# A change to a kernel

A Trainium2 kernel in raw Bass. Each change is traced through the code before it is run; then its result is given, and at the end why.

## The inputs

From the reference program:

~~~python
D_MODEL = 1024
BATCH = 1
SEQ = 1024
DEPTH = 1
CHUNK = 64
Q_BLOCK = 128
PLE_DIM = 256
DEEPNORM_ALPHA = (2 * DEPTH) ** 0.25
DEEPNORM_BETA = (8 * DEPTH) ** -0.25
LN_EPS = 1e-5
RMS_EPS = 1e-6
MIX_WIDTH = D_MODEL
HEAD_DIM = 64
POOL_WIDTH = MIX_WIDTH // 4
POOL_GROUPS = 4
POOL_GROUP_DIM = POOL_WIDTH // POOL_GROUPS
POOL_WINDOWS = (2, 4, 8, 16)
SSD_WIDTH = 3 * MIX_WIDTH // 8
SSD_HEADS = SSD_WIDTH // HEAD_DIM
SSD_GROUPS = 2
SSD_STATE = 128
SSD_CONV = 4
SSD_XBC_WIDTH = SSD_WIDTH + 2 * SSD_GROUPS * SSD_STATE
SB_WIDTH = MIX_WIDTH - POOL_WIDTH - SSD_WIDTH
SB_HEADS = SB_WIDTH // HEAD_DIM
COL_POOL = 0
COL_Z = COL_POOL + POOL_WIDTH
COL_XBC = COL_Z + SSD_WIDTH
COL_DT = COL_XBC + SSD_XBC_WIDTH
COL_Q = COL_DT + SSD_HEADS
COL_K = COL_Q + SB_WIDTH
COL_V = COL_K + SB_WIDTH
IN_COLS = COL_V + SB_WIDTH
D_FF = ((8 * D_MODEL // 3 + 255) // 256) * 256
FFN_CONV = 3
kernel_name = 'hybrid_pool_ssd_stickbreak_deepnorm_trunk'
_drawn_inputs = setup_inputs
def setup_inputs(seed: int = 0) -> dict:
    key = jax.random.key(seed)
    ks = jax.random.split(key, 26)
    def nrm(k, shape, scale):
        return jax.random.normal(k, shape, jnp.float32) * scale
    dt0 = jnp.exp(jax.random.uniform(ks[6], (DEPTH, SSD_HEADS), jnp.float32, np.log(1e-3), np.log(1e-1)))
    return {
        'x': nrm(ks[0], (BATCH, SEQ, D_MODEL), 1.0),
        'p': nrm(ks[1], (DEPTH, BATCH, SEQ, PLE_DIM), 1.0),
        'w_in': nrm(ks[2], (DEPTH, D_MODEL, IN_COLS), D_MODEL ** -0.5),
        'pool_w': nrm(ks[3], (DEPTH, POOL_GROUPS, POOL_GROUP_DIM, POOL_GROUP_DIM), POOL_GROUP_DIM ** -0.5),
        'pool_scale': 1.0 + nrm(ks[4], (DEPTH, POOL_WIDTH), 0.1),
        'ssd_conv_w': nrm(ks[5], (DEPTH, SSD_CONV, SSD_XBC_WIDTH), SSD_CONV ** -0.5),
        'ssd_conv_b': nrm(ks[7], (DEPTH, SSD_XBC_WIDTH), 0.01),
        'ssd_dt_bias': dt0 + jnp.log(-jnp.expm1(-dt0)),
        'ssd_a_log': jnp.log(jax.random.uniform(ks[8], (DEPTH, SSD_HEADS), jnp.float32, 1.0, 16.0)),
        'ssd_d': 1.0 + nrm(ks[9], (DEPTH, SSD_HEADS), 0.1),
        'ssd_norm_w': 1.0 + nrm(ks[10], (DEPTH, SSD_WIDTH), 0.05),
        'w_out': nrm(ks[11], (DEPTH, MIX_WIDTH, D_MODEL), MIX_WIDTH ** -0.5 * DEEPNORM_BETA),
        'ln1_g': 1.0 + nrm(ks[12], (DEPTH, D_MODEL), 0.05),
        'ln1_b': nrm(ks[13], (DEPTH, D_MODEL), 0.01),
        'ffn_w_up': nrm(ks[14], (DEPTH, D_MODEL, 2 * D_FF), D_MODEL ** -0.5),
        'ffn_conv_w': nrm(ks[15], (DEPTH, FFN_CONV, 2 * D_FF), FFN_CONV ** -0.5),
        'ffn_conv_b': nrm(ks[16], (DEPTH, 2 * D_FF), 0.01),
        'ffn_w_down': nrm(ks[17], (DEPTH, D_FF, D_MODEL), D_FF ** -0.5 * DEEPNORM_BETA),
        'ln2_g': 1.0 + nrm(ks[18], (DEPTH, D_MODEL), 0.05),
        'ln2_b': nrm(ks[19], (DEPTH, D_MODEL), 0.01),
        'ple_w_gate': nrm(ks[20], (DEPTH, D_MODEL, D_MODEL), D_MODEL ** -0.5),
        'ple_w_proj': nrm(ks[21], (DEPTH, PLE_DIM, D_MODEL), PLE_DIM ** -0.5 * DEEPNORM_BETA),
    }
def setup_inputs(seed=0):
    import zlib
    import numpy as np
    out = dict(_drawn_inputs(seed))
    spreads = {}
    factors = {'pool_scale': 2.836,
     'ssd_conv_b': 8.0,
     'ssd_d': 2.94,
     'ssd_norm_w': 3.986,
     'ln1_b': 5.434,
     'ffn_conv_b': 8.0,
     'ln2_b': 5.693}
    for name, (base, spread) in spreads.items():
        noise = np.random.default_rng([zlib.crc32(name.encode()), seed]).standard_normal(out[name].shape)
        drawn = base * np.exp(spread * noise) if base else spread * noise
        out[name] = __import__('jax').numpy.asarray(drawn.astype(out[name].dtype))
    for name, factor in factors.items():
        out[name] = (out[name] * factor).astype(out[name].dtype)
    return out
~~~

## The kernel

This version passes the check below. Parts that the changes do not touch are left out, as marked.

~~~python
from contextlib import ExitStack
import numpy as np
import concourse.bass as bass
from concourse import mybir
F32 = mybir.dt.float32
F32R = mybir.dt.float32r
I32 = mybir.dt.int32
SIGN = -2 ** 31
ALU = mybir.AluOpType
ACT = mybir.ActivationFunctionType
P = 128
D = 1024
S = 1024
HALF = 512
KT = D // P
MT = S // P
HEAD = 64
POOL_W = 256
SSD_W = 384
# ... lines 20 to 37 left out
COL_DT = COL_XBC + SSD_W + 4 * STATE
COL_Q = COL_DT + SSD_HEADS
COL_K = COL_Q + 384
COL_V = COL_K + 384
# ... lines 42 to 52 stand in the diff
FFN0 = len(UNITS)
UNITS += [("up", i) for i in range(4)]
UNIT = {u: n for n, u in enumerate(UNITS)}
RAWS = 2
RINGS = 3
RING_OF = {}
for _n, _u in enumerate(UNITS):
    if _u[0] in ("in", "gate", "up"):
        RING_OF[_n] = len(RING_OF)
# ... lines 62 to 67 left out
Z_AT = {PER_PAIR * g + t: MT * g + i for g in range(PAIRS) for i, t in enumerate(Z_TICKS)}
TURN_TICKS = (15, 16)
BANK_TASKS = sorted([(PER_PAIR * g + BLOCK_TICK[k] + 2 * k + 1 - kb, "weights", g, k, kb) for g in range(PAIRS)
                     for k in range(4) for kb in range(2 * k + 2)]
                    + [(PER_PAIR * g + t, "values", g + 1, h, 0) for g in range(PAIRS - 1)
                       for h, t in enumerate(TURN_TICKS)])
BANK_AT = {t[0]: i for i, t in enumerate(BANK_TASKS)}
# ... lines 75 to 80 left out
def z_block(n):
    return n // MT, MT - 1 - n % MT
def weight_column(b):
    return {7: 0, 6: 2048, 5: 3840, 4: 0, 3: 1280, 2: 2304, 1: 3072, 0: 3584}[b]
# ... lines 85 to 95 stand in the diff
    for h in range(2):
        pro.append(("turn", 0, h, p))
        p += 1
    by_step = []
    for g, window in enumerate(WINDOWS):
        pieces = []
        for i, name in enumerate(window):
# ... lines 103 to 109 left out
            if name == "C1":
                for hh in range(2):
                    pieces.append((("turn", PAIRS, hh, p), 0, 1))
                    p += 1
        cost = [1 if it[0] == "sums" else 2 if it[0] == "turn" else 4 if it[1] == "dt" else 6
# ... lines 115 to 128 left out
PROLOGUE, BY_STEP = projection_plan()
# ... lines 130 to 134 left out
for _s, _ps in enumerate(BY_STEP):
    for _it, _part, _parts in _ps:
        if _it[0] == "tile" and _it[2] == 0 and _part == 0:
            STARTS[IN_TILES.index(_it[1])] = _s
SPLIT_AT = {}
for _r in range(5, len(IN_TILES)):
    SPLIT_AT.setdefault(STARTS[_r - 2] + 1, []).append(_r)
def evacuated_at(*names):
    return 1 + max(s for s, d in enumerate(DONE_AT) for it in d if it[:2] in names)
# ... lines 144 to 148 left out
GATE_AT = [t[-1] + 1 for t in TAPS_AT]
for _name in H_TILES[7:10]:
    GATE_AT.append(max(evacuated_at(("tile", _name)) + 1, GATE_AT[-1] + 2))
MEAN_AT = [GATE_AT[5] + 3, GATE_AT[5] + 9]
# ... lines 153 to 158 stand in the diff
FULL = ([(o, 0) for o in OPERANDS] + [(d, 0) for d in (D0A, D1A, D0B, D1B)] + [(A22, 0)]
        + [(o, 1) for o in OPERANDS + (A22,)])
TAIL_OPS = ([(o, 0) for o in OPERANDS + (A22,)] + [(o, 1) for o in OPERANDS + (A22,)]
            + [(D0A, 0), (D1A, 0), (D0B, 1), (D1B, 1), (D0B, 0), (D1B, 0), (D0A, 1), (D1A, 1)])
TAIL_SLOT = {(D0A, 0): 0, (D1A, 0): 1, (D0B, 0): 2, (D1B, 0): 3, (D0A, 1): 4, (D1A, 1): 5}
PRODUCTS = {A11: 1, S1: 2, S2: 3, S3: 4, A12: 5, S4: 6, A22: 7}
LASTC = CHUNKS - 1
# ... lines 166 to 175 left out
BY_RING = {r: n for n, r in RING_OF.items()}
HI_ORDER = [(it[0], it[1], it[2]) for it in PROLOGUE + [i for d in DONE_AT for i in d]
# ... lines 178 to 192 left out
def build(nc, ctx, a, out):
# ... lines 194 to 202 left out
    def sem(name):
        return ctx.enter_context(nc.semaphore(name))
    raw = put("raw", [P, RAWS, D])
# ... lines 206 to 227 left out
    stage = over("x_stage", [P, KT, S], 0)
# ... lines 229 to 276 left out
    on = over("o_norm", [P, 4, D], 15)
    ps = ctx.enter_context(nc.psum_tensor("ps", [P, 8, HALF], F32))
    def two(i):
        return ps[:, 2 * i:2 * i + 2, :].rearrange("p b n -> p (b n)")
    def scores(hd):
        return two(1 + hd)
# ... lines 283 to 285 left out
    def table(name):
        return tab[:, TABLES.index(name), :]
    def param(name, i=0, n=1):
        c = PARAMS[name] + i
# ... lines 290 to 295 stand in the diff
    barrier = sem("barrier")
    p_full = sem("p_full")
    p_free = [sem("p_free%d" % i) for i in range(2)]
    qkv_hi = sem("qkv_hi")
# ... lines 300 to 324 left out
    y_norm, t_full, x1_done, x1_split = sem("y_norm"), sem("t_full"), sem("x1_done"), sem("x1_split")
    u_full, u_free, sig_done = sem("u_full"), sem("u_free"), sem("sig_done")
    t_made, t_hi, t_lo, n1_read = sem("t_made"), sem("t_hi"), sem("t_lo"), sem("n1_read")
# ... lines 328 to 339 left out
    def wait_evacuated(eng, p):
        eng.wait_ge(p_free[p % 2], p // 2 + 1)
    def bank_of(p):
        return ps[:, p if p < 4 else p % 2, :]
    def unit_place(n, lo):
        kind, i = UNITS[n]
        if kind == "x":
            return (xl if lo else xh)[:, i, :]
        if kind == "out":
            return (ol if lo else oh)[i][:, :]
        if kind == "p":
            return (pl if lo else ph)[:, i, :]
        if kind == "proj":
            return (pwl if lo else pwh)[:, i, :]
        return (wl if lo else wh)[:, RING_OF[n] % RINGS, :]
    def wait_ring_free(eng, n):
        if n not in RING_OF or RING_OF[n] < RINGS:
            return
        kind, i = UNITS[BY_RING[RING_OF[n] - RINGS]]
        if kind == "in":
            eng.wait_ge(p_full, PLACE[(IN_TILES[i], 1)] + 1)
        elif kind == "gate":
            eng.wait_ge(u_full, ple_item("gate", i) + 1)
# ... lines 363 to 382 stand in the diff
        s_ = TAIL_SLOT[(o, pp)] if c == LASTC and o not in PRODUCTS else (position(c, o, pp) + 4) % 6
        return (wl if lo else wh)[:, s_ // 2, s_ % 2 * HALF:(s_ % 2 + 1) * HALF]
    def op_raw(c, o, pp):
        if c == LASTC and pp and o not in PRODUCTS:
            return raw[:, raw_a if o in (D0A, D0B) else raw_b, (slice(0, HALF) if o in (D0A, D1A) else slice(HALF, D))]
        return {A11: raw[:, raw_a, 0:HALF], A12: raw[:, raw_a, HALF:D], A22: raw[:, raw_b, HALF:D],
                S1: t0[:, :], S3: t0[:, :], S2: t1, S4: t1,
                D0A: dn_raw[:, 0, :], D0B: dn_raw[:, 0, :], D1A: dn_raw[:, 1, :], D1B: dn_raw[:, 1, :]}[o]
    def wait_op_raw(eng, c, o, pp, it):
        pair = 2 * (c - 1) + pp
        if c == LASTC and pp and o not in PRODUCTS:
            r = raw_a if o in (D0A, D0B) else raw_b
            eng.wait_ge(raw_in[r], 16 * (loads_before[r] + 2 * LASTC + 1))
        elif o in (A11, A12):
            eng.wait_ge(raw_in[raw_a], 16 * (loads_before[raw_a] + pair + 1) + 32 * it)
        elif o == A22:
            eng.wait_ge(raw_in[raw_b], 16 * (loads_before[raw_b] + pair + 1) + 32 * it)
        elif o in (S1, S2, S3, S4):
# ... lines 401 to 403 left out
    def wait_op_place(eng, c, o, pp, it):
# ... lines 405 to 410 left out
        if c == 1 and q < 0:
            eng.wait_ge(u_full, 2 * KT + {0: 3, 1: 3, 2: 4, 3: 4, 4: 2, 5: 2}[q + 6])
# ... lines 413 to 419 left out
    def op_hi(c, o, pp, it=0):
        wait_op_raw(nc.scalar, c, o, pp, it)
        wait_op_place(nc.scalar, c, o, pp, it)
        nc.scalar.activation(op_place(c, o, pp, False), op_raw(c, o, pp), ACT.Copy).then_inc(op_hi_done, 1)
    def op_lo(c, o, pp, it=0):
        nc.vector.wait_ge(op_hi_done, lo_count(c, o, pp) + 18 * it)
        nc.vector.tensor_tensor(op_place(c, o, pp, True), op_raw(c, o, pp), op_place(c, o, pp, False).bitcast(F32),
                                ALU.subtract).then_inc(op_lo_done, 1)
# ... lines 428 to 436 left out
    def _(eng):
        def unit_source(n):
            kind, i = UNITS[n]
# ... lines 440 to 452 stand in the diff
        eng.dma_start(par[:, :], a["params"]).then_inc(const_in, 16)
        eng.dma_start(pool_w[:, :, :].rearrange("p t n -> p (t n)"), a["pool_w"]).then_inc(const_in, 16)
        for n in range(UNIT[("in", 2)], UNIT[("out", OUT_ORDER[-1])] + 1):
            load(n)
        eng.wait_ge(hg_done, 3)
        for m in range(MT):
# ... lines 459 to 461 left out
            if m == 0:
                load(UNIT[("gate", 0)])
                load(UNIT[("gate", 1)])
        for n in range(UNIT[("p", 0)], FFN0 + 4):
            load(n)
        def load_up(c, pp, r, it=0):
            i = 4 * c + 2 * pp + r
            eng.dma_start(raw[:, (raw_b if r else raw_a), :], a["u_up"][i + 4 * it]
                          ).then_inc(raw_in[raw_b if r else raw_a], 16)
        def load_down(c, o, it=0):
# ... lines 472 to 474 left out
        eng.wait_ge(split_done, FFN0 + 3)
        load_up(1, 0, 0)
        eng.wait_ge(split_done, FFN0 + 4)
# ... lines 478 to 497 left out
        for i, (o, r) in enumerate(((S4, raw_a), (A22, raw_b))):
            eng.wait_ge(op_lo_done, lo_count(LASTC, o, 1))
            eng.dma_start(raw[:, r, :], a["u_down"][2 * LASTC + i]).then_inc(raw_in[r], 16)
# ... lines 501 to 518 left out
    def _(eng):
# ... lines 520 to 524 left out
        def piece(it, part, parts):
            kind, name, h, p = it
            bank = bank_of(p)
            if part == 0 and p >= 4:
                wait_evacuated(eng, p - 2 if p >= 6 else p - 4)
            if kind == "tile":
                i = IN_TILES.index(name)
                n = UNIT[("in", i)]
                slot = RING_OF[n] % RINGS
                if part == 0 and h == 0:
                    eng.wait_ge(split_done, n + 1)
                for kt in range(part * KT // parts, (part + 1) * KT // parts):
                    c = slice(kt * P, (kt + 1) * P)
                    s_ = slice(h * HALF, (h + 1) * HALF)
                    if name == "dt":
                        mm(bank, wh[:, slot, c], xh[:, kt, s_], start=kt == 0, stop=False)
                        last = mm(bank, wh[:, slot, c], xl[:, kt, s_], start=False, stop=kt == KT - 1)
                    else:
                        last = three(bank, wh[:, slot, c], wl[:, slot, c], xh[:, kt, s_], xl[:, kt, s_],
                                     kt == 0, kt == KT - 1)
            elif kind == "turn":
                for hh_ in range(2):
                    wait_evacuated(eng, PLACE[(TURNED[name], hh_)])
                src = dtt if TURNED[name] == "dt" else vt[0]
                for j in range(4):
                    last = nc.tensor.transpose(bank[:, j * P:(j + 1) * P], src[:, (4 * h + j) * P:(4 * h + j + 1) * P],
                                               table("ident"))
            else:
                eng.wait_ge(dt_v, 2)
                mm(bank[:, 0:DTN], table("tri_le"), sm[:, 5, :], start=True, stop=True)
                last = mm(bank[:, 64:64 + DTN], table("ones"), sm[:, 5, :], start=True, stop=True)
            if part == parts - 1:
                last.then_inc(p_full, 1)
        def z_scores(n):
# ... lines 559 to 565 left out
            s_, qc = g % 2, slice(b * P, (b + 1) * P)
# ... lines 567 to 594 left out
        def values(i):
# ... lines 596 to 602 left out
                    wait_evacuated(eng, PLACE[("turn0", h)])
            for hd in range(2):
                c = slice(2 * hd * P + (P if first else 0), (2 * hd + 2) * P)
                last = mm(ps[:, 7, c], vn[g % 2][:, kb, :], un[:, c], start=first and hd == 0, stop=True,
# ... lines 607 to 628 stand in the diff
                turn_weights(BANK_AT[t])
            elif t in BANK_AT:
                turn_values(BANK_AT[t])
            for pc in (BY_STEP[t] if t < NTICK else []):
                piece(*pc)
        meet(eng, 1)
        def bank_pair(name):
# ... lines 636 to 638 left out
            elif before:
                eng.wait_ge(d_free[pair], before)
            return two(pair)
        def turn(dst, src):
# ... lines 643 to 646 left out
        def out_rows(m, kts):
# ... lines 648 to 652 left out
            for kt in kts:
                eng.wait_ge(split_done, UNIT[("out", kt)] + 1)
# ... lines 655 to 663 left out
        for name in TASKS:
# ... lines 665 to 721 left out
            elif kind == "po":
                for h in range(2):
                    s_ = slice(h * HALF, (h + 1) * HALF)
                    last = mm(dst[:, s_], pool_w[:, i, :], ht[:, 10 + i, s_], start=True, stop=True)
            elif kind == "rm":
                for j in range(3):
# ... lines 728 to 730 left out
                    for h in range(2):
                        s_ = slice(h * HALF, (h + 1) * HALF)
                        last = mm(dst[:, s_], table("rms_%d" % j), cv[:, 3 + j, s_], start=j == 0, stop=j == 2)
            elif kind == "sp":
                for h in range(2):
                    s_ = slice(h * HALF, (h + 1) * HALF)
                    if i == 0:
                        eng.wait_ge(rms_done, h + 1)
                    last = mm(dst[:, s_], table("from_last" if i else "from_first"), tmp[:, s_],
                              start=True, stop=True)
            last.then_inc(d_full, 1)
        for kt in OUT_ORDER[5:]:
# ... lines 743 to 746 left out
        def back(m):
# ... lines 748 to 750 left out
            dst = two(2 + m % 2)
            for kt in range(KT):
                last = turn(dst[:, kt * P:(kt + 1) * P], yn[:, m % 2, kt * P:(kt + 1) * P])
            last.then_inc(t_full, 1)
        for m in range(2, MT):
            eng.wait_ge(y_read, m - 1)
# ... lines 757 to 775 stand in the diff
            c = slice(j * P, (j + 1) * P)
            for h in range(2):
                s_ = slice(h * HALF, (h + 1) * HALF)
                for i in range(PLE_TILES):
                    last = three(dst[:, s_], pwh[:, i, c], pwl[:, i, c], ph[:, i, s_], pl[:, i, s_],
# ... lines 781 to 793 stand in the diff
            proj_item(j)
        for j in range(2, KT):
            if j == 2:
                eng.wait_ge(u_free, 1)
            else:
                eng.wait_ge(sig_done, j)
            gate_item(j)
            eng.wait_ge(u_free, 2 * j - 1)
            proj_item(j)
        def first_up(t):
            n = FFN0 + t
            dst, slot = up_row(t // 2, t % 2), RING_OF[n] % RINGS
            if t == 1:
                eng.wait_ge(sig_done, KT)
# ... lines 808 to 815 stand in the diff
            bank, t_h, t_l = {
                A11: (x, mh[:, 0:4, first], ml[:, 0:4, first]), S1: (x + 1, t1h, t1l), S2: (y + 1, t2h, t2l),
                S3: (y, mh[:, 0:4, second], ml[:, 0:4, second]), A12: (x, mh[:, 4:8, first], ml[:, 4:8, first]),
# ... lines 819 to 822 left out
            for kt in range(4):
                k = slice(kt * P, (kt + 1) * P)
# ... lines 825 to 829 left out
        def down(c, k, it=0):
            j, h = k // 2, k % 2
            s_, jc = slice(h * HALF, (h + 1) * HALF), slice(j % 4 * P, (j % 4 + 1) * P)
# ... lines 833 to 843 left out
        def last_down(q, jp, k):
            pp, i = divmod(k, 2)
            h_h, h_l = (h2h, h2l) if pp else (hh, hl)
            s_ = slice(q * QUARTER, (q + 1) * QUARTER)
# ... lines 848 to 857 left out
        def even(c, it=0):
# ... lines 859 to 872 left out
        def even_last(c, it=0):
            eng.wait_ge(combined, 10 * (c - 1) + 3 + 10 * it)
            product(c, A22, 0, it)
        def odd(c, it=0):
# ... lines 877 to 894 left out
        def chunk(c, it=0):
# ... lines 896 to 902 left out
        def turn_back(m, halves=(0, 1)):
# ... lines 904 to 949 left out
    def _(eng):
        act = nc.scalar.activation
        def evacuate(it):
            kind, name, h, p = it
            if kind == "sums":
                return
            eng.wait_ge(p_full, p + 1)
            bank = bank_of(p)
            s_ = slice(h * HALF, (h + 1) * HALF)
            if kind == "turn":
                dst = dtt[:, s_] if name == 3 else vn[0][:, 4 * h:4 * h + 4, :].rearrange("p m n -> p (m n)")
                act(dst, bank, ACT.Copy).then_inc(p_free[p % 2], 1)
            elif name in H_TILES:
                if name == "z2":
                    eng.wait_ge(dt_v, 1)
                if name in ("z0", "z1"):
                    eng.wait_ge(pooled, 2)
                if name in ("p0", "p1"):
                    eng.wait_ge(av_done, 2 * TASKS_A_PAIR)
                act(ht[:, H_TILES.index(name), s_], bank, ACT.Copy).then_inc(p_free[p % 2], 1)
            elif name in TURNED:
                g = TURNED.index(name)
                if name == "v2":
                    eng.wait_ge(av_done, TASKS_A_PAIR)
                dst = dtt if name == "dt" else vt[g % 2]
                act(dst[:, s_], bank, ACT.Copy).then_inc(p_free[p % 2], 1)
# ... lines 976 to 982 stand in the diff
        hi(UNIT[("in", 2)])
        for it in PROLOGUE[:4]:
# ... lines 985 to 991 stand in the diff
            keys = (b + 1) * P
            z = scores(hd)[:, 0:keys]
            if hd == 0:
# ... lines 995 to 997 left out
        def outputs(g, k):
            eng.wait_ge(av_done, TASKS_A_PAIR * g + sum(2 * j + 2 for j in range(k, 4)))
            q = slice(2 * k * P, (2 * k + 2) * P)
            act(sb[0:HEAD, g, q], ps[0:HEAD, 7, 0:2 * P], ACT.Copy)
            act(sb[HEAD:P, g, q], ps[HEAD:P, 7, 2 * P:4 * P], ACT.Copy).then_inc(o_out, 1)
        for n in range(NTICK + LAG):
            if n in BANK_AT:
                eng.wait_ge(wt_full, BANK_AT[n] + 1)
            if n in BANK_AT and n not in TASK_AT:
                _, _, g, h, _ = BANK_TASKS[BANK_AT[n]]
                act(vn[g % 2][:, 4 * h:4 * h + 4, :].rearrange("p m n -> p (m n)"), ps[:, 6, :],
                    ACT.Copy).then_inc(wt_out, 1)
            if n in TASK_AT:
                _, k, kb = AV_TASKS[TASK_AT[n]]
                c0 = P if kb == 2 * k + 1 else 0
                pair = lambda ap: ap.rearrange("p (h n) -> p h n", h=2)[:, :, c0:]
                act(pair(un[:, :]), pair(ps[:, 6, :]), ACT.Copy).then_inc(wt_out, 1)
            if n - 1 in TASK_AT and AV_TASKS[TASK_AT[n - 1]][2] == 0:
# ... lines 1016 to 1021 stand in the diff
                sticks(Z_AT[n - 1], 1)
            for it in (DONE_AT[n - 1] if 1 <= n <= NTICK else []):
                evacuate(it)
# ... lines 1025 to 1034 left out
            if n in MEAN_AT:
                i = MEAN_AT.index(n)
                eng.wait_ge(pool_sum, i + 1)
                for src, rows in ((pa, slice(0, HEAD)), (pb, slice(HEAD, P))):
# ... lines 1039 to 1067 left out
        for g in range(2):
            src, free = task("bt%d" % g)
            act(bn[:, g, :, :].rearrange("p m n -> p (m n)"), src, ACT.Copy).then_inc(free, 1)
# ... lines 1071 to 1083 left out
        for g in range(PAIRS):
            act(mh[:, 5 + g, :], sb[:, g, :], ACT.Copy).then_inc(mixh, 1)
        for g in range(2):
            src, free = task("cb%d" % g)
            act(cb[:, g, :], src, ACT.Copy).then_inc(free, 1)
# ... lines 1089 to 1094 left out
        for k in range(2):
            src, free = task("po%d" % k)
            act(mh[:, k, :], src, ACT.Copy, scale=param("pool_scale", k)).then_inc(mixh, 1)
# ... lines 1098 to 1105 left out
        for k, unit in enumerate(OUT_ORDER[5:]):
# ... lines 1107 to 1109 left out
            act(mh[:, 2 + i, :], cv[:, i, :], ACT.Copy).then_inc(mixh, 1)
# ... lines 1111 to 1131 left out
        for j in range(KT):
            item = ple_item("gate", j)
            eng.wait_ge(u_full, item + 1)
            if j >= 2:
                eng.wait_ge(u_free, 2 * j - 2)
            act(sig[:, j % 2, :], two(item % 2), ACT.Sigmoid).then_inc(sig_done, 1)
            if j < 4:
                eng.wait_ge(t_made, 4 * j + 1)
                act(t1h[:, j, :], t0[:, :], ACT.Copy).then_inc(t_hi, 1)
# ... lines 1141 to 1143 left out
        def tap(c, pp, r, it=0):
            t = 2 * pp + r
            if c == 0:
                eng.wait_ge(u_full, 2 * KT + t + 1)
# ... lines 1148 to 1154 left out
        def silu(c, pp, it=0):
            eng.wait_ge(row_done, 4 * c + 2 * pp + 1 + 4 * it)
            act(cf[:, 0, :], cf[:, 0, :], ACT.Silu).then_inc(silu_ff, 1)
        def h_high(c, pp, it=0):
# ... lines 1159 to 1163 left out
            act((h2h if c == LASTC else hh)[pp][:, :], cf[:, 0, :], ACT.Copy).then_inc(hh_done, 1)
        def p1_copy(c, pp, it=0):
# ... lines 1166 to 1170 left out
            act(pu[:, 0, :], ps[:, X_BANK[pp], :], ACT.Copy).then_inc(p1_done, 1)
        eng.wait_ge(u_full, 2 * KT)
        act(t2h[:, :, :], sum_t[0][:, :, :], ACT.Copy).then_inc(t_hi, 4)
        for i in range(2):
            act(t4h[:, 2 * i:2 * i + 2, :], sum_4[i][:, :, :], ACT.Copy).then_inc(t_hi, 2)
# ... lines 1176 to 1185 left out
        eng.wait_ge(n1_read, 1)
        act(mh[:, 0:4, HALF:S], sum_t[1][:, :, :], ACT.Copy).then_inc(t_hi, 4)
# ... lines 1188 to 1196 left out
        def chunk(c, it=0):
# ... lines 1198 to 1268 left out
    def _(eng):
        v = nc.vector
        chained = [0]
        def link(ins):
            chained[0] += 1
            ins.then_inc(dve_chain, 1)
            eng.wait_ge(dve_chain, chained[0])
        def evacuate(it):
            kind, name, h, p = it
            if kind == "sums":
                eng.wait_ge(p_full, p + 1)
                v.tensor_copy(sm[:, 6:8, :], ps[:, p % 2, 0:128].rearrange("p (k n) -> p k n", k=2)[:, :, 0:DTN]
                              ).then_inc(p_free[p % 2], 1)
                wait_evacuated(eng, p)
                v.tensor_tensor(sm[:, 8, :], sm[:, 7, :], sm[:, 6, :], ALU.subtract).then_inc(decay_done, 1)
            elif kind == "turn" and name == 3:
                wait_evacuated(eng, p)
                f = slice(4 * h * SSD_HEADS, 4 * (h + 1) * SSD_HEADS)
                by_tile = lambda ap: ap.rearrange("p (m n) -> p m n", m=4)
                src = by_tile(dtt[:, h * HALF:(h + 1) * HALF])
                link(v.tensor_tensor(by_tile(sm[:, 0, f]), src[:, :, 0:SSD_HEADS],
                                     by_tile(param("dt_bias", 4 * h * SSD_HEADS, 4 * SSD_HEADS)), ALU.add))
                link(v.tensor_tensor(by_tile(sm[:, 0, f]), by_tile(sm[:, 0, f]), src[:, :, HEAD:HEAD + SSD_HEADS],
                                     ALU.add))
            elif kind == "tile" and name[0] in "qk":
                g, s_ = int(name[1]), slice(h * HALF, (h + 1) * HALF)
                eng.wait_ge(qkv_hi, HI_ORDER.index((kind, name, h)) + 1)
                hi_, lo_ = (qh, ql) if name[0] == "q" else (kh, kl)
                v.tensor_tensor(lo_[g % 2][:, s_], bank_of(p), hi_[g % 2][:, s_].bitcast(F32),
                                ALU.subtract).then_inc(p_free[p % 2], 1)
        def split_dt(n):
            eng.wait_ge(hi_done, n + 1)
            second = lambda ap: ap.rearrange("p (k c) -> p k c", k=KT)[:, :, HEAD:HEAD + SSD_HEADS]
            h_, l_ = unit_place(n, False), unit_place(n, True)
# ... lines 1303 to 1309 stand in the diff
        for it in PROLOGUE[:4]:
            evacuate(it)
        lo(UNIT[("in", 3)])
        lo(UNIT[("in", 4)])
        for it in PROLOGUE[4:]:
            evacuate(it)
# ... lines 1316 to 1324 left out
        for n in range(NTICK + LAG):
# ... lines 1326 to 1345 left out
            for j, at in enumerate(TAPS_AT):
                if n in at:
# ... lines 1348 to 1350 left out
                    ins = v.scalar_tensor_tensor(out=cv[:, j, b:], in0=ht[:, j, :S - b],
# ... lines 1352 to 1355 left out
                    else:
                        ins.then_inc(conv_done, 1)
# ... lines 1358 to 1375 left out
        for k in range(4):
            src, free = task("xt%d" % k)
            for c in range(2):
                ch = 2 * k + c
                ins = v.tensor_tensor(heads(xdt[:, ch, :]), heads(src[:, c * HALF:c * HALF + SSD_W]),
                                      per_head(3, ch), ALU.mult)
                (ins.then_inc(free, 1) if c else ins.then_inc(xdt_done, 1))
        def argument(h):
# ... lines 1384 to 1386 left out
            for c in range(MT):
                t = slice(c * P, (c + 1) * P)
                ins = v.scalar_tensor_tensor(out=tmp[:, t], in0=src[:, t],
                                             scalar=sm[:, 6, c * SSD_HEADS + h:c * SSD_HEADS + h + 1],
                                             in1=table("cap_le"), op0=ALU.subtract, op1=ALU.min)
            ins.then_inc(arg_done, 1)
# ... lines 1393 to 1406 left out
        for k in range(4):
            src, free = task("st%d" % k)
            for c in range(2 if k < 3 else 1):
# ... lines 1410 to 1413 left out
                ins = v.tensor_tensor(hs[:, ch + 1, :], hs[:, ch + 1, :], src[:, c * HALF:c * HALF + SSD_W], ALU.add)
                if c or k == 3:
                    ins.then_inc(free, 1)
# ... lines 1417 to 1433 left out
        for k in range(2):
            src, free = task("po%d" % k)
            eng.wait_ge(mixh, 4 + k)
            v.scalar_tensor_tensor(out=ml[:, k, :], in0=src, scalar=param("pool_scale", k),
                                   in1=mh[:, k, :].bitcast(F32), op0=ALU.mult, op1=ALU.subtract).then_inc(free, 1)
        gated(2)
        eng.wait_ge(split_done, UNIT[("out", 7)])
# ... lines 1441 to 1446 left out
        def mix_lo(k):
            i = (1, 0, 2)[k]
            eng.wait_ge(mixh, 6 + k)
            v.tensor_tensor(ml[:, 2 + i, :], cv[:, i, :], mh[:, 2 + i, :].bitcast(F32),
                            ALU.subtract).then_inc(ssd_split, 1)
# ... lines 1452 to 1456 left out
        for h in range(2):
            s_ = slice(h * HALF, (h + 1) * HALF)
            v.reciprocal(tmp[:, s_], tmp[:, s_]).then_inc(rms_done, 1)
# ... lines 1460 to 1475 left out
        def split_x1(m):
# ... lines 1477 to 1479 left out
            v.tensor_tensor(ml[:, :, t], acc[:, :, t], mh[:, :, t].bitcast(F32), ALU.subtract).then_inc(x1_split, 1)
# ... lines 1481 to 1505 left out
        for j in range(KT):
            item = ple_item("proj", j)
            eng.wait_ge(sig_done, j + 1)
            if j < 4:
                eng.wait_ge(t_hi, j + 1)
                v.tensor_tensor(t1l[:, j, :], t0[:, :], t1h[:, j, :].bitcast(F32), ALU.subtract).then_inc(t_lo, 1)
            eng.wait_ge(u_full, item + 1)
            v.tensor_tensor(sig[:, j % 2, :], sig[:, j % 2, :], two(item % 2), ALU.mult).then_inc(u_free, 1)
# ... lines 1514 to 1520 left out
        def taps(c, pp, r, it=0, parts=(1, 2)):
# ... lines 1522 to 1532 left out
        def glu(c, pp, it=0):
# ... lines 1534 to 1536 left out
        def h_low(c, pp, it=0):
            eng.wait_ge(hh_done, 2 * c + pp + 1 + 2 * it)
            h_h, h_l = (h2h, h2l) if c == LASTC else (hh, hl)
            v.tensor_tensor(h_l[pp][:, :], cf[:, 0, :], h_h[pp][:, :].bitcast(F32), ALU.subtract).then_inc(h_done, 1)
        def combine(c, pp, step, it=0):
# ... lines 1542 to 1546 left out
            if step == 1:
                eng.wait_ge(p1_done, 2 * (c - 1) + pp + 1 + 2 * it)
                ins = v.tensor_tensor(u2, p1, ps[:, y + 1, :], ALU.add)
            elif step == 2:
                eng.wait_ge(combined, n + 1 + 10 * it)
                ins = v.tensor_tensor(p1, u2, ps[:, x + 1, :], ALU.add)
            elif step == 3:
                eng.wait_ge(combined, n + 2 + 10 * it)
                ins = v.tensor_tensor(ps[:, y + 1, :], p1, ps[:, y, :], ALU.add)
            elif step == 4:
                ins = v.tensor_tensor(ps[:, x + 1, :], u2, ps[:, x + 1, :], ALU.add)
            else:
                ins = v.tensor_tensor(ps[:, y, :], u2, ps[:, y, :], ALU.add)
            ins.then_inc(combined, 1)
        def add_down(c, ks, it=0):
# ... lines 1562 to 1581 left out
        v.tensor_tensor(t2l[:, :, :], sum_t[0][:, :, :], t2h[:, :, :].bitcast(F32), ALU.subtract).then_inc(t_lo, 4)
        for i in range(2):
            eng.wait_ge(t_hi, 10 + 2 * i)
            v.tensor_tensor(t4l[:, 2 * i:2 * i + 2, :], sum_4[i][:, :, :], t4h[:, 2 * i:2 * i + 2, :].bitcast(F32),
                            ALU.subtract).then_inc(t_lo, 2)
# ... lines 1587 to 1595 left out
        v.tensor_tensor(ml[:, 0:4, HALF:S], sum_t[1][:, :, :], mh[:, 0:4, HALF:S].bitcast(F32),
                        ALU.subtract).then_inc(t_lo, 4)
# ... lines 1598 to 1606 left out
        def chunk(c, it=0):
# ... lines 1608 to 1697 left out
        def final_statistics(m, halves=(0, 1)):
            for h in halves:
                eng.wait_ge(o_full, 2 * m + h + 1 if m < MT - 2 else 2 * (MT - 2) + (1, 3, 2, 4)[2 * (m - MT + 2) + h])
                ins = v.bn_stats(st[:, m, 6 * h:6 * h + 6], rows(m)[:, h * HALF:(h + 1) * HALF])
# ... lines 1702 to 1737 left out
    def _(eng):
        g = nc.gpsimd
        chained = [0]
        def link(ins):
            chained[0] += 1
            ins.then_inc(pool_chain, 1)
            eng.wait_ge(pool_chain, chained[0])
        def doubled(dst, src, k, rows, done=None):
            link(g.tensor_copy(dst[rows, :k], src[rows, :k]))
            ins = g.tensor_tensor(dst[rows, k:], src[rows, k:], src[rows, :S - k], ALU.add)
            if done is None:
                link(ins)
            else:
                ins.then_inc(done, 1)
        every, upper = slice(0, P), slice(HEAD, P)
        def mean_and_rest(i):
            eng.wait_ge(pool_scaled, i + 1)
            link(g.tensor_tensor(pb[:, 0:16], pb[:, 0:16], table("pool_cnt")[:, 16 * i:16 * i + 16], ALU.mult))
            g.tensor_tensor(ht[:, 10 + i, :], pb[:, :], ht[:, 10 + i, :], ALU.subtract).then_inc(pooled, 1)
            eng.wait_ge(pooled, i + 1)
        def gate(j):
# ... lines 1759 to 1789 left out
        pair, before = task_place("st3")
        eng.wait_ge(d_free[pair], before + 1)
        for k in range(PAIRS):
            eng.wait_ge(mixh, k + 1)
            g.tensor_tensor(ml[:, 5 + k, :], sb[:, k, :], mh[:, 5 + k, :].bitcast(F32),
                            ALU.subtract).then_inc(sb_split, 1)
# ... lines 1796 to 1799 left out
        for j in range(4):
            if j:
                eng.wait_ge(t_lo, j)
            g.tensor_tensor(t0[:, :], acc[:, j, hi_half], acc[:, j, lo_half], ALU.subtract).then_inc(t_made, 1)
            eng.wait_ge(t_made, 4 * j + 1)
            g.tensor_tensor(sum_t[0][:, j, :], acc[:, 4 + j, hi_half], t0[:, :], ALU.subtract).then_inc(t_made, 1)
            g.tensor_tensor(sum_t[1][:, j, :], acc[:, 4 + j, hi_half], acc[:, j, hi_half],
                            ALU.subtract).then_inc(t_made, 1)
            eng.wait_ge(t_made, 4 * j + 3)
            g.tensor_tensor(sum_4[j // 2][:, j % 2, :], acc[:, 4 + j, lo_half], sum_t[0][:, j, :],
                            ALU.subtract).then_inc(t_made, 1)
        def weight_sums(c, pp, it=0):
# ... lines 1812 to 1821 left out
            g.tensor_tensor(t1, t0[:, :], wa[:, 0:HALF], ALU.subtract).then_inc(sum_done, 1)
            eng.wait_ge(op_lo_done, lo_count(c, S1, pp) + 18 * it)
            eng.wait_ge(sum_done, n + 2 + 8 * it)
            g.tensor_tensor(t0[:, :], wa[:, 0:HALF], wb[:, 0:HALF], ALU.subtract).then_inc(sum_done, 1)
            eng.wait_ge(op_lo_done, lo_count(c, S2, pp) + 18 * it)
            g.tensor_tensor(t1, wa[:, HALF:D], t1, ALU.subtract).then_inc(sum_done, 1)
# ... lines 1828 to 1908 left out
~~~

## The check

Each version is built for the chip and then run in the instruction-level simulator with its race detector on. The run must end, and the outputs must be finite and agree with the reference within bounds. A version can fail by a data race, a semaphore race, a deadlock, NaN or inf, wrong values, a read of memory that it has not written, or a refusal by the build. The simulator fills memory that was never written with NaN and refuses most reads of bytes that still belong to an earlier tile.

## Change 1, to the kernel above

~~~diff
--- before.py
+++ after.py
@@ -42,11 +42,12 @@
 H_TILES = ["x0", "x1", "x2", "B0", "B1", "C0", "C1", "z0", "z1", "z2", "p0", "p1"]
 WINDOWS = [["v1", "q1", "k1", "x0", "x1", "x2"], ["v2", "q2", "k2", "B0", "B1", "C0"],
            ["p0", "p1", "dt", "C1", "z0", "z1", "z2"]]
-IN_TILES = ["v0", "q0", "k0"] + [t for w in WINDOWS for t in w]
+IN_TILES = ["q0", "k0", "v0"] + [t for w in WINDOWS for t in w]
 IN_COLS = {"q": COL_Q, "k": COL_K, "v": COL_V, "x": COL_XBC, "B": COL_XBC + SSD_W,
            "C": COL_XBC + SSD_W + 2 * STATE, "z": COL_Z, "p": 0}
 TURNED = ["v0", "v1", "v2", "dt"]
-UNITS = [("in", 0), ("in", 1)] + [("x", i) for i in range(KT)] + [("in", i) for i in range(2, len(IN_TILES))]
+UNITS = [("in", 0), ("x", 0), ("in", 1)] + [("x", i) for i in range(1, KT)]
+UNITS += [("in", i) for i in range(2, len(IN_TILES))]
 OUT_ORDER = [5, 6, 7, 0, 1, 3, 2, 4]
 UNITS += [("out", i) for i in OUT_ORDER] + [("gate", 0), ("gate", 1)] + [("p", i) for i in range(PLE_TILES)]
 UNITS += [("proj", i) for i in range(PLE_TILES)] + [("gate", i) for i in range(2, KT)]
@@ -85,11 +86,13 @@
 def ple_item(kind, j):
     return (2 * j if j > 1 else j) + (0 if kind == "gate" else 1 if j > 1 else 2)
 def raw_place(n):
-    return n if n < UNIT[("x", 0)] else n - KT
+    return sum(1 for u in UNITS[:n] if u[0] != "x")
+def raw_before(n):
+    return max(i for i in range(n) if UNITS[i][0] != "x" and raw_place(i) == raw_place(n) - RAWS)
 def projection_plan():
     p = 0
     pro = []
-    for name in ("v0", "q0", "k0"):
+    for name in IN_TILES[:3]:
         for h in range(2):
             pro.append(("tile", name, h, p))
             p += 1
@@ -153,6 +156,7 @@
 DT_AT = evacuated_at(("turn", 3)) + 1
 SUMS_AT = 2 + next(s for s, d in enumerate(DONE_AT) if any(it[0] == "sums" for it in d))
 QUARTER = 2 * P
+HALVES = (slice(0, HALF), slice(HALF, S))
 A11, S1, S2, S3, A12, S4, A22 = "a11", "s1", "s2", "s3", "a12", "s4", "a22"
 OPERANDS = (A11, S1, S2, S3, A12, S4)
 D0A, D1A, D0B, D1B = "d0a", "d1a", "d0b", "d1b"
@@ -290,6 +294,8 @@
         return par[:, c:c + n]
     const_in = sem("const_in")
     x_raw = [sem("x_raw%d" % i) for i in range(KT)]
+    first_in = [sem("first_in%d" % i) for i in range(2)]
+    first_hi, first_lo = sem("first_hi"), sem("first_lo")
     raw_in = [sem("raw_in%d" % i) for i in range(RAWS)]
     hi_done = sem("hi_done")
     split_done = sem("split_done")
@@ -363,20 +369,22 @@
         else:
             eng.wait_ge(u_full, 2 * KT + i + 1)
     def unit_raw(n):
-        return stage[:, UNITS[n][1], :] if UNITS[n][0] == "x" else raw[:, n % RAWS, :]
+        return stage[:, UNITS[n][1], :] if UNITS[n][0] == "x" else raw[:, raw_place(n) % RAWS, :]
     def hi(n):
         if UNITS[n][0] == "x":
             nc.scalar.wait_ge(x_raw[UNITS[n][1]], 16)
         else:
-            nc.scalar.wait_ge(raw_in[n % RAWS], 16 * (raw_place(n) // RAWS + 1))
+            nc.scalar.wait_ge(raw_in[raw_place(n) % RAWS], 16 * (raw_place(n) // RAWS + 1))
         wait_ring_free(nc.scalar, n)
         nc.scalar.activation(unit_place(n, False), unit_raw(n), ACT.Copy).then_inc(hi_done, 1)
     def lo(n, eng=nc.vector):
         eng.wait_ge(hi_done, n + 1)
         eng.tensor_tensor(unit_place(n, True), unit_raw(n), unit_place(n, False).bitcast(F32),
                                 ALU.subtract).then_inc(split_done, 1)
+    FIRST = ((0, HALVES[0]), (1, HALVES[0]), (1, HALVES[1]), (0, HALVES[1]))
     raw_a, raw_b = (FFN0 + 4) % RAWS, (FFN0 + 5) % RAWS
-    loads_before = [sum(1 for n, u in enumerate(UNITS) if u[0] != "x" and n % RAWS == r) for r in range(RAWS)]
+    loads_before = [sum(1 for n, u in enumerate(UNITS) if u[0] != "x" and raw_place(n) % RAWS == r)
+                    for r in range(RAWS)]
     def op_place(c, o, pp, lo):
         if c == LASTC and pp and o in (D0B, D1B):
             return (last_l if lo else last_h)[:, (D0B, D1B).index(o), :]
@@ -440,13 +448,17 @@
             return a["u_" + kind][i]
         def load(n):
             if raw_place(n) >= RAWS:
-                eng.wait_ge(split_done, n - RAWS + 1 if raw_place(n) >= 2 * RAWS else n - KT - RAWS + 1)
-            eng.dma_start(raw[:, n % RAWS, :], unit_source(n)).then_inc(raw_in[n % RAWS], 16)
+                eng.wait_ge(split_done, raw_before(n) + 1)
+            r = raw_place(n) % RAWS
+            eng.dma_start(raw[:, r, :], unit_source(n)).then_inc(raw_in[r], 16)
         def load_x(i):
             eng.dma_start(stage[:, i, :], unit_source(UNIT[("x", i)])).then_inc(x_raw[i], 16)
-        load(0)
-        load_x(0)
-        load(1)
+        h0, h1 = HALVES
+        eng.dma_start(raw[:, 0, h0], unit_source(0)[:, h0]).then_inc(first_in[0], 16)
+        eng.dma_start(stage[:, 0, h0], unit_source(1)[:, h0]).then_inc(first_in[1], 16)
+        eng.dma_start(stage[:, 0, h1], unit_source(1)[:, h1]).then_inc(x_raw[0], 16)
+        eng.dma_start(raw[:, 0, h1], unit_source(0)[:, h1]).then_inc(raw_in[0], 16)
+        load(UNIT[("in", 1)])
         for i in range(1, KT):
             load_x(i)
         eng.dma_start(tab[:, :, :].rearrange("p t n -> p (t n)"), a["tables"]).then_inc(const_in, 16)
@@ -607,22 +619,29 @@
                           skip_group_check=True)
             last.then_inc(av_done, 1)
         for kt in range(KT):
-            eng.wait_ge(split_done, UNIT[("x", kt)] + 1)
+            if kt:
+                eng.wait_ge(split_done, UNIT[("x", kt)] + 1)
             c = slice(kt * P, (kt + 1) * P)
             for kind, name, h, p in PROLOGUE[:4]:
                 s_ = slice(h * HALF, (h + 1) * HALF)
                 i = IN_TILES.index(name)
+                if kt == 0 and i == 0:
+                    eng.wait_ge(first_lo, 2 + h)
+                elif kt == 0 and h == 0:
+                    eng.wait_ge(split_done, UNIT[("in", 1)] + 1)
                 last = three(bank_of(p), wh[:, i, c], wl[:, i, c], xh[:, kt, s_], xl[:, kt, s_],
                              kt == 0, kt == KT - 1)
                 if kt == KT - 1:
                     last.then_inc(p_full, 1)
-        for it in PROLOGUE[4:]:
-            if it[0] == "turn":
-                eng.wait_ge(const_in, 48)
+        for it in PROLOGUE[4:6]:
             piece(it, 0, 1)
+        eng.wait_ge(const_in, 48)
         for t in range(NTICK + LAG):
             if t in Z_AT:
                 z_scores(Z_AT[t])
+            if t == 0:
+                for it in PROLOGUE[6:]:
+                    piece(it, 0, 1)
             if t - 1 in TASK_AT:
                 values(BANK_AT[t - 1])
             if t in TASK_AT:
@@ -757,19 +776,18 @@
             out_rows(m, OUT_ORDER).then_inc(y_full, 1)
             back(m - 2)
         back(MT - 2)
-        def column_tile(dst, slot, n, halves):
+        def column_tile(dst, slot, n, spans):
             eng.wait_ge(split_done, n + 1)
-            for h in halves:
-                s_ = slice(h * HALF, (h + 1) * HALF)
+            for s_ in spans:
                 for kt in range(KT):
                     c = slice(kt * P, (kt + 1) * P)
                     last = three(dst[:, s_], wh[:, slot, c], wl[:, slot, c], mh[:, kt, s_], ml[:, kt, s_],
                                  kt == 0, kt == KT - 1)
             return last
-        def gate_item(j, halves=(0, 1)):
+        def gate_item(j, spans=HALVES):
             n = UNIT[("gate", j)]
-            last = column_tile(two(ple_item("gate", j) % 2), RING_OF[n] % RINGS, n, halves)
-            if 1 in halves:
+            last = column_tile(two(ple_item("gate", j) % 2), RING_OF[n] % RINGS, n, spans)
+            if spans[-1].stop == S:
                 last.then_inc(u_full, 1)
         def proj_item(j):
             dst = two(ple_item("proj", j) % 2)
@@ -781,13 +799,14 @@
                                  i == 0, i == PLE_TILES - 1)
             last.then_inc(u_full, 1)
         eng.wait_ge(x1_split, MT // 2)
-        gate_item(0, (0,))
+        gate_item(0, HALVES[:1])
         back(MT - 1)
         eng.wait_ge(y_read, MT)
-        gate_item(1, (0,))
-        eng.wait_ge(x1_split, MT)
-        gate_item(0, (1,))
-        gate_item(1, (1,))
+        gate_item(1, HALVES[:1])
+        for q in (2, 3):
+            eng.wait_ge(x1_split, 2 * q + 2)
+            for j in range(2):
+                gate_item(j, (slice(q * QUARTER, (q + 1) * QUARTER),))
         eng.wait_ge(split_done, UNIT[("proj", 1)] + 1)
         for j in range(2):
             eng.wait_ge(sig_done, j + 1)
@@ -808,8 +827,8 @@
             elif t == 2:
                 eng.wait_ge(u_free, 2 * KT)
             elif t == 3:
-                column_tile(dst, slot, n, (1,)).then_inc(n1_read, 1)
-            column_tile(dst, slot, n, (0,) if t == 3 else (0, 1)).then_inc(u_full, 1)
+                column_tile(dst, slot, n, HALVES[1:]).then_inc(n1_read, 1)
+            column_tile(dst, slot, n, HALVES[:1] if t == 3 else HALVES).then_inc(u_full, 1)
         def product(c, o, pp, it=0):
             first, second = slice(0, HALF), slice(HALF, S)
             x, y = X_BANK[pp], Y_BANK[pp]
@@ -976,7 +995,14 @@
             else:
                 g = int(name[1])
                 act((qh if name[0] == "q" else kh)[g % 2][:, s_], bank, ACT.Copy).then_inc(qkv_hi, 1)
-        for n in range(UNIT[("in", 2)]):
+        for i, (n, s_) in enumerate(FIRST):
+            eng.wait_ge((first_in[0], first_in[1], x_raw[0], raw_in[0])[i], 16)
+            ins = act(unit_place(n, False)[:, s_], unit_raw(n)[:, s_], ACT.Copy)
+            if i < 3:
+                ins.then_inc(first_hi, 1)
+            else:
+                ins.then_inc(hi_done, 2)
+        for n in range(2, UNIT[("in", 2)]):
             hi(n)
         eng.wait_ge(const_in, 48)
         nc.scalar.preload_act_table(ACT.Sigmoid)
@@ -985,7 +1011,8 @@
             evacuate(it)
         hi(UNIT[("in", 3)])
         hi(UNIT[("in", 4)])
-        for it in PROLOGUE[4:]:
+        for it in PROLOGUE[4:6]:
+            wait_evacuated(eng, it[3] - 2)
             evacuate(it)
         def sticks(n, hd):
             _, b = z_block(n)
@@ -1016,6 +1043,9 @@
                 outputs(*AV_TASKS[TASK_AT[n - 1]][:2])
             if n in Z_AT:
                 sticks(Z_AT[n], 0)
+                if n == 0:
+                    for it in PROLOGUE[6:]:
+                        evacuate(it)
                 if z_block(Z_AT[n])[1] < 4:
                     sticks(Z_AT[n], 1)
             elif n - 1 in Z_AT and z_block(Z_AT[n - 1])[1] >= 4:
@@ -1303,7 +1333,18 @@
             link(v.tensor_tensor(l_, unit_raw(n), h_.bitcast(F32), ALU.subtract))
             v.tensor_copy(second(h_), second(l_).bitcast(F32)).then_inc(split_done, 1)
         link(v.memset(zero[:, :], 0.0))
-        for n in range(UNIT[("in", 2)] + 1):
+        for i, (n, s_) in enumerate(FIRST):
+            if i < 3:
+                eng.wait_ge(first_hi, i + 1)
+            else:
+                eng.wait_ge(hi_done, 2)
+            ins = v.tensor_tensor(unit_place(n, True)[:, s_], unit_raw(n)[:, s_], unit_place(n, False)[:, s_].bitcast(F32),
+                                  ALU.subtract)
+            if i < 3:
+                ins.then_inc(first_lo, 1)
+            else:
+                ins.then_inc(split_done, 2)
+        for n in range(2, UNIT[("in", 2)] + 1):
             lo(n)
         eng.wait_ge(const_in, 48)
         link(v.tensor_scalar(cap_gt[:, :], table("cap_le"), -1.0, NEG / SCALE, ALU.mult, ALU.max))
~~~

### Trace

1. Hunks in order.
- `IN_TILES` starts q0, k0, v0. `UNITS` becomes in0=0, x0=1, in1=2, x1..x7=3..9, in2=10; from 10 on it is unchanged.
- `raw_place` counts non-x units; `raw_before` is new; the prologue follows `IN_TILES[:3]`.
- `HALVES`; semaphores `first_in[0..1]`, `first_hi`, `first_lo`.
- `unit_raw`, `hi`, `loads_before` use `raw_place`; `FIRST`.
- Loads: units 0 and 1 are split in halves.
- PE prologue: new waits at kt=0; `PROLOGUE[6:]` moves into tick 0.
- `column_tile` and `gate_item` take spans; quarter spans.
- ACT: `FIRST` high copies, a new `wait_evacuated`, turn evacuations moved into tick 0.
- DVE: `FIRST` low parts.

2. Raw slots. `raw_place`: in0→0, in1 (n=2)→1, in2 (n=10)→2, n≥10→n−8. KT=8 is even, so slot parity for n≥10 equals `n % RAWS`, and `raw_a`, `raw_b` still name the same slots. `loads_before`: before, units 0 and 1 gave one load per slot; now 0 and 2 do the same, so counts are equal. `raw_before(10)`=0 waits `split_done`≥1; `raw_before(11)`=2 waits ≥3; `raw_before(12)`=10 waits ≥11. `split_done` steps 0→2 (after `FIRST`), 3 (unit 2), 4 and on. The value 2 comes from the last DVE read of `raw[:, 0, h1]`. The h0 read is DVE instruction i=0, three earlier in the FIFO queue. The wait ≥1 is met only by that +2 increment, a single event.

3. DMA counts. `raw_in[0]` gets 16 from the h1 half of unit 0; `hi(10)` waits 16·(2//2+1)=32, met by `load(10)`. That load is issued after `split_done`≥1, downstream of ACT's wait on `raw_in[0]`≥16, so two DMAs never share the semaphore in flight. `hi(2)` waits `raw_in[1]`≥16. `x_raw[0]` gets 16 from the h1 half only, and ACT i=2 reads only that half. Each `FIRST` entry matches its DMA: (0,h0) `first_in[0]`, (1,h0) `first_in[1]`, (1,h1) `x_raw[0]`, (0,h1) `raw_in[0]`.

4. `hi_done` is 2 after `FIRST`, then 3 after `hi(2)`; `lo(2)` waits n+1=3. DVE i waits `first_hi`≥i+1 for i<3 and `hi_done`≥2 for i=3, each the producer of exactly the half it reads.

5. PE at kt=0. `PROLOGUE`: p0,p1=q0; p2,p3=k0; p4,p5=v0; p6,p7=turns. Banks: 0,1,2,3, then 0,1,0,1. q0 h=0 needs `wh/wl[:,0,0:128]` (`first_lo` 1) and x0 h0 (`first_lo` 2): wait 2. h=1 needs x0 h1: wait 3. k0 waits `split_done`≥3, which also follows the +2 for `wl[:,0,512:]`, first read at kt=4. kt=1 waits `UNIT[("x",1)]`+1=4; kt=7 waits 10. Ring slots: in0→0, in1→1, in2→2, equal to `i`. v0 in `piece` waits `split_done`≥11.

6. `p_free` order. Who increments now? p0..p3 are q/k tiles: ACT copies the high part (`qkv_hi`), DVE increments `p_free[p % 2]`. So `p_free[0]`: p0→1, p2→2 from DVE, p4→3 from ACT; `p_free[1]` alike. Could ACT's p4 increment overtake DVE's p2? PE starts p4 after only `wait_evacuated(p-4)`=p0. The new line `wait_evacuated(eng, it[3] - 2)` makes ACT wait `p_free[0]`≥2 before p4 and `p_free[1]`≥2 before p5, which fixes the order. p6 and p7 are incremented by ACT after p4 and p5: values 4.

7. Banks 2 and 3. `scores(0)` is `two(1)`, banks 2 and 3, which held k0 (p2, p3) until DVE's subtract. `z_scores(0)` writes them at tick 0 if 0 is in `Z_AT`; the `n == 0` branch under `if n in Z_AT` presumes so. What does PE know by then? Its printed waits are `p_free[0]`≥1 and `p_free[1]`≥1 (p4, p5) and `split_done`≥11. `lo(10)` precedes DVE's evacuations, so it says nothing of p2, p3. Previously the turns ran before tick 0 and their waits covered everything earlier. Now `z_scores(0)` comes before them. It reads `qh/kh/ql/kl[0]` and so needs the same DVE instructions for data. Lines 559 to 565, which hold its waits, are left out. If they use `PLACE[("k0", h)]`, they follow the reorder: ≥2 on both semaphores, and one wait covers data and banks. Block 0 has b=7, keys 1024, so both halves of k are needed. The printed lines cannot settle this.

8. Turns in tick 0. p6 waits `wait_evacuated(4)` (`p_free[0]`≥3) and `PLACE[("v0", hh)]`=4,5, giving ≥3 on both. Bank 0 is free and `vt[0]` is written. `const_in`≥48 now stands before the loop, ahead of `table("ident")`. p7 waits p5. The `BY_STEP[0]` pieces follow: p8 waits p6, `p_free[0]`≥4.

9. Deadlock at tick 0? PE order: `z_scores(0)`, p6, p7, p8. ACT order: evacuate p4, p5, `sticks(0,0)`, evacuate p6, p7. ACT p4 needs `p_full`≥5 and DVE p2; DVE p2 needs `qkv_hi`≥3 from ACT's earlier `PROLOGUE[:4]`. Before that ACT runs `hi(11)` and `hi(12)`. `hi(11)`: ring 3 reuses slot 0 (q0), waits `p_full`≥2. `hi(12)`: k0, `p_full`≥4. `load(11)` needs `split_done` 3 and `load(12)` needs 11, both available. `sticks(0,0)` needs `z_scores(0)`, issued before p6; evacuating p6 needs `p_full`≥7, which depends only on ACT's p4, p5. DVE: `lo(11)`, `lo(12)` after p0..p3, then `PROLOGUE[4:]` does nothing (v tile; turn with name 0). `HI_ORDER` is built from `PROLOGUE` and q0 still precedes k0. No cycle forms. `vn[0]` is read by `values` after `PLACE[("turn0", h)]`.

10. Later ring reuse: in5 takes slot 2 and waits `PLACE[("v0",1)]`+1=6, met early. `SPLIT_AT` uses `STARTS[_r - 2]` from index 3, unchanged names. v1 goes to `vt[1]`, q1/k1 to index 1.

11. Gate quarters. gate0 uses `two(0)`, gate1 `two(1)`. q=2: columns 512:768, tokens of m=4,5, waits `x1_split`≥6. q=3: 768:1024, waits ≥8. Both quarters lie in one bank (1 or 3). The q=3 `start` clears that bank's written-bits, but the Trainium skill's "PSUM — Partial Sum Buffer" states that data stays; the q=2 group is complete and never accumulated again. `u_full` fires at stop==1024: gate0 then gate1, the earlier order. Is bank 3 free at q=2, with `x1_split` 6 instead of 8? `back(6)` wrote `two(2)`, `back(7)` `two(3)`, banks 4 to 7. `out_rows` outputs are read once `y_read`≥8, waited before gate1. Splits of m=6,7 write other columns of `mh`, `ml`. `first_up` spans equal the old halves.

12. Weighing. Counts, slots and the gate quarters close on printed lines. The riskiest new access is ACT's `p_free` increment for p4/p5, closed by `wait_evacuated(eng, it[3] - 2)`. Open is the reuse of banks 2 and 3 in `z_scores(0)`, decided in omitted lines. A further risk is the detector's view of `split_done`≥1 and of same-engine ordering in step 2. No printed line shows a fault, so a pass is expected; a race is the next likeliest outcome.

Verdict before the run: it passes the check (chance of passing: 70 in 100).

### Result

The version passed the check.

## Why change 1 passed

A near version failed with a semaphore race:

~~~text
SemaphoreRace: PE (I-561) waits for semaphore $119 p_free0 >= 2, which can be met by DVE (I-7039) (incremented it to 2) and also by Activation (I-5707) (incremented it to 3): on hardware the wait may pass after either.
~~~

From that version to this one:

~~~diff
--- before.py
+++ after.py
@@ -1012,5 +1012,6 @@
         hi(UNIT[("in", 3)])
         hi(UNIT[("in", 4)])
-        for it in PROLOGUE[4:]:
+        for it in PROLOGUE[4:6]:
+            wait_evacuated(eng, it[3] - 2)
             evacuate(it)
         def sticks(n, hd):
@@ -1043,4 +1044,7 @@
             if n in Z_AT:
                 sticks(Z_AT[n], 0)
+                if n == 0:
+                    for it in PROLOGUE[6:]:
+                        evacuate(it)
                 if z_block(Z_AT[n])[1] < 4:
                     sticks(Z_AT[n], 1)
~~~

The weakest place is the counting on `p_free`. `wait_evacuated` reads `p_free[p % 2] >= p // 2 + 1` as "piece p is out", which holds only if the increments arrive in piece order. The rule comes from the message: an increment that a wait does not count, but that could meet it in place of one that it counts, must be ordered after the wait or after the increments that it counts.

With q0, k0, v0 first, `p_free[0]` gets 1 and 2 from DVE (p0, p2) and 3 from ACT (p4, v0). PE starts p4 after `wait_evacuated(eng, p - 4)`, only `p_free[0]`≥1. In the near version nothing held ACT's p4 increment behind DVE's p2 subtract. This is the message: PE I-561 waits ≥2, met by DVE I-7039 or Activation I-5707. That PE wait is not printed; it is likely the wait for k0 in `z_scores`, which could then read `kl[0]` unfinished and overwrite bank 2 under DVE's read (not run on a chip).

`wait_evacuated(eng, it[3] - 2)` makes ACT see `p_free[0]`≥2 before p4 and `p_free[1]`≥2 before p5, so only DVE can produce the value 2.

In the original order v0 came first. ACT's increments for p0 and p1 preceded its `qkv_hi` copies, which DVE waits for, and p2 to p5 were all incremented by DVE.

The trace in hindsight. Step 6 decided it: it listed who increments `p_free` and named the closing wait. Step 7 rested on left-out lines and a guess about `z_scores`; the pass shows no race on banks 2 and 3 in the simulator, and the near message shows that PE does wait `p_free0 >= 2`, which fits the guess. Step 11 rested on left-out lines for the banks of `out_rows` and the tokens per `x1_split` count; the pass raises nothing there. The doubts about `split_done`≥1 and DVE queue order in step 2 are settled for the race detector only; the chip was not run.

To carry over. When a reorder changes which engine increments a shared counting semaphore, list each increment by engine and value. Check for each wait that the increments it does not count, where they could meet it in place of counted ones, are ordered after the wait or after the increments that it counts.
